# A change to a kernel

A Trainium2 kernel in Tile for eight cores. Each change is traced through the code before it is run; then its result is given, and at the end why.

## The inputs

From the reference program:

~~~python
D_MODEL = 1024
BATCH = 1
SEQ = 1024
DEPTH = 2
N_META = 16
BLOCK = 128
MLA_HEADS = 4
Q_LORA = 256
KV_LORA = 256
QK_NOPE = 128
QK_ROPE = 64
QK_HEAD = QK_NOPE + QK_ROPE
V_HEAD = 128
MLA_WIDTH = MLA_HEADS * V_HEAD
RET_HEADS = 4
RET_HEAD = 128
RET_WIDTH = RET_HEADS * RET_HEAD
MIX_WIDTH = MLA_WIDTH + RET_WIDTH
IN_SIZES = (Q_LORA, KV_LORA, QK_ROPE, RET_WIDTH, RET_WIDTH, RET_WIDTH, RET_WIDTH)
N_IN = sum(IN_SIZES)
D_FF = -(-(8 * D_MODEL) // (3 * 256)) * 256
ROPE_BASE = 10000.0
EPS = 1e-6
NEG_INF = -1e30
kernel_name = "hybrid_mla_retention_swiglu"
_drawn_inputs = setup_float32
def setup_float32(seed: int = 0) -> dict:
    key = jax.random.key(0)
    ks = jax.random.split(key, 20)
    def w(k, shape, fan_in):
        return jax.random.normal(k, shape, jnp.float32) * fan_in ** -0.5
    def gain(k, shape):
        return 1.0 + 0.02 * jax.random.normal(k, shape, jnp.float32)
    return {
        "x": jax.random.normal(ks[0], (BATCH, SEQ, D_MODEL), jnp.float32),
        "meta_tokens": jax.random.normal(ks[1], (N_META, D_MODEL), jnp.float32),
        "attn_norm_g": gain(ks[2], (DEPTH, D_MODEL)),
        "w_in": w(ks[3], (DEPTH, D_MODEL, N_IN), D_MODEL),
        "q_a_norm_g": gain(ks[4], (DEPTH, Q_LORA)),
        "w_q_b": w(ks[5], (DEPTH, Q_LORA, MLA_HEADS * QK_HEAD), Q_LORA),
        "kv_a_norm_g": gain(ks[6], (DEPTH, KV_LORA)),
        "w_kv_b": w(ks[7], (DEPTH, KV_LORA, MLA_HEADS * (QK_NOPE + V_HEAD)), KV_LORA),
        "q_norm_g": gain(ks[8], (DEPTH, QK_HEAD)),
        "k_norm_g": gain(ks[9], (DEPTH, QK_HEAD)),
        "mla_out_norm_g": gain(ks[10], (DEPTH, MLA_WIDTH)),
        "ret_norm_g": gain(ks[11], (DEPTH, RET_WIDTH)),
        "ret_norm_b": 0.02 * jax.random.normal(ks[12], (DEPTH, RET_WIDTH), jnp.float32),
        "w_out": w(ks[13], (DEPTH, MIX_WIDTH, D_MODEL), MIX_WIDTH),
        "ffn_norm_g": gain(ks[14], (DEPTH, D_MODEL)),
        "w_gate_up": w(ks[15], (DEPTH, D_MODEL, 2 * D_FF), D_MODEL),
        "w_down": w(ks[16], (DEPTH, D_FF, D_MODEL), D_FF),
    }
def setup_float32(seed=0):
    import zlib
    import numpy as np
    out = dict(_drawn_inputs(seed))
    spreads = {}
    factors = {'q_a_norm_g': 4.605,
     'q_norm_g': 4.995,
     'k_norm_g': 4.458,
     'mla_out_norm_g': 3.331,
     'ret_norm_g': 6.061,
     'ret_norm_b': 5.621,
     'ffn_norm_g': 3.393}
    for name, (base, spread) in spreads.items():
        noise = np.random.default_rng([zlib.crc32(name.encode()), seed]).standard_normal(out[name].shape)
        drawn = base * np.exp(spread * noise) if base else spread * noise
        out[name] = __import__('jax').numpy.asarray(drawn.astype(out[name].dtype))
    for name, factor in factors.items():
        out[name] = (out[name] * factor).astype(out[name].dtype)
    return out
def setup_inputs():
    return {k: jnp.asarray(v).astype(jnp.bfloat16) for k, v in setup_float32(0).items()}
~~~

## The kernel

This version passes the check below. Parts that the changes do not touch are left out, as marked.

~~~python
import ml_dtypes
import numpy as np
import concourse.bass as bass
import concourse.tile as tile
from concourse import mybir
from concourse.replica_groups import get_hbm_peer
F32 = mybir.dt.float32
BF = mybir.dt.bfloat16
FH = mybir.dt.float16
ACT = mybir.ActivationFunctionType
ALU = mybir.AluOpType
AX = mybir.AxisListType
ALL = ("core_a", "core_b", "hbm")
GROUPS = [list(range(8))]
T = 130
EPS = 1e-6
NEG = -1e30
def input_shard_spec():
    return {"x": (None, ALL, None), "meta_tokens": (ALL, None)}
def host_tables():
    gam = 1.0 - 2.0 ** (-5.0 - np.arange(4, dtype=np.float64))
    lg = np.log(gam)
# ... lines 23 to 30 left out
    def ang(dim, pos):
        inv = (10000.0 ** (-np.arange(0, dim, 2, dtype=np.float32) / np.float32(dim))).astype(np.float32)
        return (pos.astype(np.float32)[:, None] * inv[None, :]).astype(np.float32)
    for c in range(8):
# ... lines 35 to 37 left out
        rope[c, :, 0] = np.tile(np.cos(am).T, (4, 1))
        rope[c, :, 1] = np.tile(np.sin(am).T, (4, 1))
        rope[c, :, 2] = np.tile(np.cos(ar).T, (2, 1))
        rope[c, :, 3] = np.tile(np.sin(ar).T, (2, 1))
# ... lines 42 to 88 left out
def kernel(tc, ins, outs):
    nc = tc.nc
    V, S, G, P, SY = nc.vector, nc.scalar, nc.gpsimd, nc.tensor, nc.sync
# ... lines 92 to 96 left out
    with ExitStack() as st:
        cp = st.enter_context(tc.sbuf_pool(name="cst", bufs=1))
        wp = st.enter_context(tc.sbuf_pool(name="wts", bufs=1))
        ap_ = st.enter_context(tc.sbuf_pool(name="act", bufs=1))
        pp = st.enter_context(tc.psum_pool(name="ps", bufs=1))
        def mm(shape=(128, 512), dt=F32, n=None):
            return pp.tile(list(shape), dt, name="mm", tag="mm", bufs=8)
        SH = {"kh16": ("x16", 2), "rv16": ("x16", 2), "qh16": ("x16", 2), "rk_": ("rn", 1), "rqn": ("rn", 1), "sqn": ("sqn", 1),
              "sqn2": ("sqn", 1), "xt": ("b2k", 2), "mt": ("b2k", 2), "sq": ("b2k", 2), "om": ("b2k", 2), "hT": ("hg", 1), "identf": ("on", 2),
              "sS0": ("aa", 1), "sS1": ("hg", 1)}
        def act(name, shape, dt, bufs=1):
            tag, bufs = SH.get(name, (name, bufs))
            return ap_.tile(list(shape), dt, name=name, tag=tag, bufs=bufs)
        def bc(ap, shape):
            return ap.to_broadcast(list(shape))
        st.enter_context(tc.manual_schedule(engines={mybir.EngineType.PE, mybir.EngineType.Activation, mybir.EngineType.DVE, mybir.EngineType.SP}))
        ones = cp.tile([128, 768], BF, name="ones")
        S.dma_start(out=ones[:], in_=tabs["ones"][:, :])
        xt = act("xt", [128, 1024], BF)
        SY.dma_start(out=xt[:], in_=ins["x"][0])
        dum = cp.tile([128, 512], BF, name="dum")
        V.memset(dum[:], 0.0)
        epsc = cp.tile([128, 2], F32, name="epsc")
        V.memset(epsc[:, 0:1], EPS)
        V.memset(epsc[:, 1:2], 192 * EPS)
        def warm(n):
            pw = mm([128, 512])
            for i in range(n):
                P.matmul(pw[:], dum[:, 0:128], dum[:], start=True, stop=True)
        ga1 = cp.tile([16, 128], BF, name="ga1")
        SY.dma_start(out=ga1[:], in_=ins["attn_norm_g"].rearrange("l (k p) -> (l k) p", p=128))
        mt = act("mt", [2, 1024], BF)
        S.dma_start(out=mt[:], in_=ins["meta_tokens"][:, :])
        S.preload_act_table_set("natural_log_exp_and_others")
        rope = cp.tile([128, 4, T], F32, name="rope")
        G.dma_start(out=rope[:].rearrange("p a t -> p (a t)"), in_=tabs["rope"][bass.ds(pid * 128, 128), :])
        ga2 = cp.tile([12, 256], BF, name="ga2")
        V.memset(ga2[:], 0.0)
        gb = cp.tile([40, 128], BF, name="gb")
        off = {"k_norm_g": 8, "q_norm_g": 10}
        S.dma_start(out=ga2[0:4, 0:128], in_=ins["kv_a_norm_g"].rearrange("l (k p) -> (l k) p", p=128))
        SY.dma_start(out=ga2[8:10, 0:192], in_=ins["k_norm_g"][:, :])
        mats = cp.tile([128, 640], FH, name="mats")
        S.dma_start(out=mats[:], in_=tabs["mats"][:, :])
        pc = cp.tile([128, 172], F32, name="pc")
        G.dma_start(out=pc[:], in_=tabs["percore"][bass.ds(pid * 128, 128), :])
        mask = cp.tile([128, 1024], BF, name="mask")
        G.dma_start(out=mask[:], in_=tabs["mask"][bass.ds(pid * 128, 128), :])
        S.dma_start(out=ga2[4:8, 0:128], in_=ins["q_a_norm_g"].rearrange("l (k p) -> (l k) p", p=128))
        S.dma_start(out=ga2[10:12, 0:192], in_=ins["q_norm_g"][:, :])
        cst = cp.tile([128, 1536], FH, name="cst")
# ... lines 148 to 161 left out
        qrz = cp.tile([128, 4, T], FH, name="qrz")
        V.memset(qrz[:], 0.0)
        pmz2 = cp.tile([128, 2, 128], FH, name="pmz2")
        V.memset(pmz2[:], 0.0)
        qmz = cp.tile([128, 3, 4, 32], FH, name="qmz")
        V.memset(qmz[:], 0.0)
        sz = cp.tile([128, 2, 128], FH, name="sz")
        V.memset(sz[:], 0.0)
        mallv = cp.tile([128, 512], FH, name="mallv")
        G.memset(mallv[:], 0.0)
        diag = cp.tile([128, 32, 128], FH, name="diag")
        def gains(nm, g_, n, w_=1):
            gf = cp.tile([128, w_, n], F32, name=nm + "f")
# ... lines 175 to 182 left out
        h = cp.tile([128, 8, T], F32, name="h")
# ... lines 184 to 190 left out
        V.tensor_copy(out=h[:, 0:4, 0:128], in_=pst[0][:])
        S.copy(h[:, 4:8, 0:128], pst[1][:])
        V.tensor_copy(out=h[:, :, 128:130], in_=psm[:])
        GN = gains("ga1", ga1, 16)
        def ring(name, shape, tag="ring", bufs=7):
            return wp.tile(list(shape), BF, name=name, tag=tag, bufs=bufs)
        queue = []
        def wdma(out, in_, after=None):
            d = SY.dma_start(out=out, in_=in_)
            queue.append(d)
            if after is not None:
                tc.add_manual_dep(d.ins, after.ins.name, mybir.DependencyInfo(mybir.DependencyClass.Sync, mybir.DependencyReason.DATA),
                                  reason="behind the exchange")
            if len(queue) > 3:
                tc.add_manual_dep(d.ins, queue[-4].ins.name, mybir.DependencyInfo(mybir.DependencyClass.Sync, mybir.DependencyReason.DATA),
                                  reason="bounded queue")
        def wload(l):
            w = {"late": [], "later": []}
            win = ins["w_in"][l].rearrange("(k p) n -> p k n", p=128)
            wa = wp.tile([128, 8, 576], BF, name="wa", tag="wa", bufs=1)
            wdma(wa[:, :, 256:576], win[:, :, 256:576])
            wkv = wp.tile([128, 2, 1024], BF, name="wkv", tag="wkv", bufs=1)
            wdma(wkv[:], ins["w_kv_b"][l].rearrange("(k p) n -> p k n", p=128))
            wdma(wa[:, :, 0:256], win[:, :, 0:256])
            wq = wp.tile([128, 2, 768], BF, name="wq", tag="wq", bufs=1)
            w["a"], w["kv"], w["q"] = wa, wkv, wq
            for i, nm in ((1, "rk"), (2, "rv"), (0, "rq"), (3, "rg")):
                t = ring("w" + nm, [128, 8, 512])
                w[nm] = t
                def rload(k, after=None, t=t, i=i):
                    wdma(t[:, k:k + 4], win[:, k:k + 4, 576 + 512 * i:1088 + 512 * i], after)
                if l == 0 and nm != "rk":
                    w["late"] += [lambda after=None, f=rload: f(0, after), lambda after=None, f=rload: f(4, after)]
                    if nm == "rq":
                        w["late"].append(lambda after=None: wdma(cst[:], tabs["cst"][:, :]))
                else:
                    rload(0)
                    rload(4)
                if nm == "rk":
                    wqs = ins["w_q_b"][l].rearrange("(k p) (h d) -> p k h d", p=128, h=4)
                    for k in range(2):
                        wdma(wq[:, k, 0:512].rearrange("p (h d) -> p h d", h=4), wqs[:, k, :, 0:128])
                        wdma(wq[:, k, 512:768].rearrange("p (h d) -> p h d", h=4), wqs[:, k, :, 128:192])
            wo = ins["w_out"][l].rearrange("(k p) n -> p k n", p=128)
            for i in range(2):
                t = ring("wo%d" % i, [128, 4, 1024])
                w["o%d" % i] = t
                kk = 4 * i
                for k in (0, 2):
                    f = lambda after=None, t=t, k=k, kk=kk: wdma(t[:, k:k + 2], wo[:, kk + k:kk + k + 2, :])
                    if l == 0:
                        w["later"].append(f)
                    else:
                        f()
            return w
        def fload(l, w, after):
            tags = {"g5": ("kt", 1), "g6": ("vu", 2), "g7": ("vu", 2), "d4": ("kt", 1)}
            wg = ins["w_gate_up"][l].rearrange("(k p) n -> p k n", p=128)
            if l == 0:
                tags = {"g5": ("kt", 1), "d1": ("vu", 2), "d2": ("vu", 2)}
                for i in range(6):
                    n = 256 if i < 5 else 128
                    t = ring("wg%d" % i, [128, 8, 512], *tags.get("g%d" % i, ("ring", 7)))
                    wdma(t[:, :, 0:n], wg[:, :, bass.ds(half + 256 * i, n)], after if i == 0 else None)
# ... lines 255 to 283 left out
        def powm(o, i, eps):
            S.activation(o, i, ACT.Ln, bias=epsc[:, 0:1] if eps == EPS else epsc[:, 1:2])
            S.activation(o, o, ACT.Exp, scale=-0.5)
        GRP = ((0, 3), (3, 3), (6, 2))
        class Norm:
            def __init__(self, gain, TT):
                self.gain, self.TT = gain, TT
                self.hg = act("hg", [128, 8, T], F32)
                self.sq = act("sq", [128, 8, T], BF)
                self.ps = None
            def feed(self, a, n):
                S.activation(self.sq[:, a:a + n, 0:self.TT], h[:, a:a + n, 0:self.TT], ACT.Square)
            def sums(self, a, n):
                if self.ps is None:
                    self.ps = mm([128, T])
                for k in range(a, a + n):
                    P.matmul(self.ps[:, 0:self.TT], o1024, self.sq[:, k, 0:self.TT], start=k == 0, stop=k == 7)
            def scale(self, a, n, eng):
                eng.tensor_tensor(self.hg[:, a:a + n, 0:self.TT], h[:, a:a + n, 0:self.TT],
                                bc(self.gain[:, a:a + n].unsqueeze(2), [128, n, self.TT]), op=ALU.mult)
            def finish(self):
                TT = self.TT
# ... lines 306 to 314 left out
                return hn
        def lin(ps, w, c0, n, src, t0, t1):
            for k in range(8):
                P.matmul(ps, w[:, k, c0:c0 + n], src[:, k, t0:t1], start=k == 0, stop=k == 7)
# ... lines 319 to 326 left out
        for l in range(2):
            first = l == 0
            TQ = T if first else 128
            hn = na.finish()
            KT = wp.tile([128, 2, 8, 3, T], FH, name="KT", tag="kt", bufs=1)
            VA = wp.tile([128, 8, 512], FH, name="VA", tag="vu", bufs=2)
            UA = wp.tile([128, 8, 528], FH, name="UA", tag="vu", bufs=2)
            ko, qo = off["k_norm_g"], off["q_norm_g"]
            go, bo = off["ret_norm_g"] + 4 * l, off["ret_norm_b"] + 4 * l
            def two(t, j, TT):
                if isinstance(t, list):
                    return t[j][:, :, 0:TT]
                return t[:, j, 0:2 * T].rearrange("p (a t) -> p a t", a=2)[:, :, 0:TT]
            def linear(w_, nm_, TT, js, pb):
                for j in js:
                    for i in range(2):
                        lin(two(pb, j, TT)[:, i], w_[nm_], 256 * j + 128 * i, 128, hn, 0, TT)
# ... lines 344 to 371 left out
            if first:
                V.tensor_copy(out=ga2[:, 192:256], in_=ga2[:, 128:192])
                GA = gains("ga2", ga2, 12, 2)
# ... lines 375 to 419 left out
            def q_sum():
                for j in range(2):
                    psq = mm([128, 2, T])
                    for i in range(2):
                        P.matmul(psq[:, i, 0:TQ], o1, sqn2[:, 2 * j + i, 0:TQ], start=True, stop=False)
                        P.matmul(psq[:, i, 0:TQ], opar[i], sqr[:, j, 0:TQ], start=False, stop=True)
                    powm(rqn[:, 2 * j:2 * j + 2, 0:TQ], psq[:, :, 0:TQ], 192 * EPS)
# ... lines 427 to 474 left out
            with tc.collective(replica_groups=GROUPS, shared_outs=[KT[:], VA[:], mallv[:]], sems=4, stream="kv") as cc:
# ... lines 476 to 482 left out
                for j in range(2):
                    cc.wait_inc(cc.sems[j], inc[j], acquire=[KT[:, j]])
                cc.wait_inc(cc.sems[3], i3, acquire=[mallv[:]])
                cc.wait_inc(cc.sems[2], inc[2], acquire=[VA[:]])
            for i, f in enumerate(w["late"]):
                f(klast if i == 1 else None)
            def rk_lin(j):
                if j or first:
                    while len(prk) <= j:
                        prk.append(mm([128, 2, T]))
                    linear(w, "rk", T, (j,), prk)
            def rk_copy(j):
                S.copy(kh16[:, 2 * j:2 * j + 2, :], two(prk, j, T))
            def rot(src, j, TT):
                pr = mm([128, 2, T])
                for i in range(2):
                    P.matmul(pr[:, i, 0:TT], r128T, src[:, 2 * j + i, 0:TT], start=True, stop=True)
                return pr
# ... lines 501 to 507 left out
            def rv_lin(j):
                pv_ = mm([128, 2, T])
                for i in range(2):
                    lin(pv_[:, i], w["rv"], 256 * j + 128 * i, 128, hn, 0, T)
                S.copy(rv16[:, 2 * j:2 * j + 2, :], pv_[:])
# ... lines 513 to 515 left out
            def u_k():
                pkt = mm([128, 4, 128], FH)
                for i in range(4):
                    P.transpose(pkt[:, i, :], kh[:, i, 0:128], ident)
                V.tensor_tensor(kz[:], pkt[:], bc(zeta.unsqueeze(2), [128, 4, 128]), op=ALU.mult)
# ... lines 521 to 528 left out
            def u_send():
# ... lines 530 to 533 left out
                with tc.collective(replica_groups=GROUPS, shared_outs=[UA[:]], sems=1, stream="u") as cc:
                    i2 = cc.remote_dma_broadcast_einops(UA[:], usend[:], remote_sem=cc.sems[0], repeat="R p f -> S p R f")
                    cc.wait_inc(cc.sems[0], i2, acquire=[UA[:]])
                for i, f in enumerate(w["later"]):
                    f(ucp if i == 0 else None)
# ... lines 539 to 543 left out
            srt = act("srt", [128, 4, 128], FH)
            def rq_lin(j):
                ps = mm([128, 2, T])
                for i in range(2):
                    lin(ps[:, i, 0:TQ], w["rq"], 256 * j + 128 * i, 128, hn, 0, TQ)
                S.copy(qh16[:, 2 * j:2 * j + 2, 0:TQ], ps[:, :, 0:TQ])
            def rq_rot(j):
                pr = rot(qh16, j, TQ)
                t1 = act("t1", [128, 2, T], F32, bufs=2)
                t2 = act("t2", [128, 2, T], F32, bufs=2)
                (V if first else G).tensor_tensor(t1[:, :, 0:TQ], qh16[:, 2 * j:2 * j + 2, 0:TQ], bc(rope[:, 2:3, 0:TQ], [128, 2, TQ]), op=ALU.mult)
                V.tensor_tensor(t2[:, :, 0:TQ], pr[:, :, 0:TQ], bc(rope[:, 3:4, 0:TQ], [128, 2, TQ]), op=ALU.mult)
                V.tensor_tensor(qh[:, 2 * j:2 * j + 2, 0:TQ], t1[:, :, 0:TQ], t2[:, :, 0:TQ], op=ALU.add)
                G.tensor_tensor(qx[:, 2 * j:2 * j + 2], qh[:, 2 * j:2 * j + 2, 0:128], xi.rearrange("p (h t) -> p h t", h=4)[:, 2 * j:2 * j + 2],
                                op=ALU.mult)
            def rg_lin(j):
                ps = mm([128, 2, T])
                for i in range(2):
                    lin(ps[:, i, 0:TQ], w["rg"], 256 * j + 128 * i, 128, hn, 0, TQ)
                return lambda: V.tensor_scalar(sg[:, 2 * j:2 * j + 2, 0:TQ], ps[:, :, 0:TQ], -40.0, None, op0=ALU.max)
            def silu_gate(j):
                th = act("th", [128, 2, T], F32, bufs=2)
                sj = sg[:, 2 * j:2 * j + 2, 0:TQ]
                S.activation(th[:, :, 0:TQ], sj, ACT.Exp, scale=-1.0)
                S.activation(th[:, :, 0:TQ], th[:, :, 0:TQ], ACT.Ln, bias=1.0)
                S.activation(th[:, :, 0:TQ], th[:, :, 0:TQ], ACT.Exp, scale=-1.0)
                G.tensor_tensor(sj, th[:, :, 0:TQ], sj, op=ALU.mult)
                G.tensor_tensor(sgb[:, 2 * j:2 * j + 2, 0:TQ], sj, bc(GB[:, bo + 2 * j:bo + 2 * j + 2].unsqueeze(2), [128, 2, TQ]), op=ALU.mult)
                G.tensor_tensor(sj, sj, bc(GB[:, go + 2 * j:go + 2 * j + 2].unsqueeze(2), [128, 2, TQ]), op=ALU.mult)
            def inner():
                psr = mm([128, 4, 128])
                for i in range(4):
                    P.matmul(psr[:, i, :], kh[:, i, 0:128], qh[:, i, 0:128], start=True, stop=True)
                V.tensor_tensor(srt[:], psr[:], dec.rearrange("p (h t) -> p h t", h=4), op=ALU.mult)
# ... lines 578 to 585 left out
            hd = {}
            def metascores(j):
                psm_ = mm([128, 2, 16])
                for i in range(2):
                    hh = 2 * j + i
                    P.matmul(psm_[:, i, :], qn[:, hh, 0:128], KT[:, j, :, i, 128:130], start=True, stop=False)
                    P.matmul(psm_[:, i, :], qrz[:, hh, 0:128], KT[:, j, :, 2, 128:130], start=False, stop=True)
                V.tensor_reduce(mx[:, 2 * j:2 * j + 2], psm_[:], axis=AX.X, op=ALU.max)
                S.copy(smm[:, 2 * j:2 * j + 2], psm_[:])
            def scores(hh):
                mh = act("mh", [128, 2], F32, bufs=2)
                sS = act("sS%d" % (hh % 2), [128, 1024], F32)
                for a in range(2):
                    pS = mm([128, 512])
                    P.matmul(pS[:], qn[:, hh, 0:128], KT[:, hh // 2, 4 * a:4 * a + 4, hh % 2, 0:128], start=True, stop=False)
                    P.matmul(pS[:], qrz[:, hh, 0:128], KT[:, hh // 2, 4 * a:4 * a + 4, 2, 0:128], start=False, stop=True)
                    V.tensor_tensor_reduce(out=sS[:, 512 * a:512 * a + 512], in0=pS[:], in1=mask[:, 512 * a:512 * a + 512], scale=1.0,
                                           scalar=mx[:, hh:hh + 1], op0=ALU.add, op1=ALU.max, accum_out=mh[:, a:a + 1])
                V.tensor_scalar(nb[:, hh:hh + 1], mh[:, 1:2], mh[:, 0:1], -sc, op0=ALU.max, op1=ALU.mult)
                hd["S", hh] = sS
            def probs(hh):
                pr_ = act("pr_", [128, 1024], FH, bufs=2)
                S.activation(pr_[:], hd["S", hh][:], ACT.Exp, bias=nb[:, hh:hh + 1], scale=sc, accum_out=ssum[:, hh:hh + 1])
                S.activation(pmz2[:, hh % 2, 0:16], smm[:, hh, :], ACT.Exp, bias=nb[:, hh:hh + 1], scale=sc, accum_out=ssum[:, 4 + hh:5 + hh])
                s_ = ssum[:, hh:hh + 1]
                hd["P", hh] = pr_
            def turn(hh):
                pT = mm([128, 8, 128], FH)
                for i in range(8):
                    P.transpose(pT[:, i, :], hd["P", hh][:, 128 * i:128 * i + 128], ident)
                pX = mm([128, 128], FH)
                P.transpose(pX[:], pmz2[:, hh % 2, :], ident)
                pt = act("pt", [128, 8, 128], FH, bufs=2)
                V.tensor_copy(out=pt[:], in_=pT[:])
                ptm = act("ptm", [128, 128], FH, bufs=2)
                V.tensor_copy(out=ptm[:], in_=pX[:])
                hd["T", hh] = (pt, ptm)
            def values(hh):
                pt, ptm = hd["T", hh]
                hd["O", hh] = mm([128, 128])
                po = hd["O", hh][:]
                P.matmul(po, ptm[:], mallv[:, 128 * hh:128 * hh + 128], start=True, stop=False)
                for i in range(8):
                    P.matmul(po, pt[:, i, :], VA[:, i, 128 * hh:128 * hh + 128], start=False, stop=i == 7)
            def rms_rows(po_, l2, ss, nm):
# ... lines 631 to 636 left out
                return o
            def on_a(hh):
                s_ = ssum[:, hh:hh + 1]
                V.tensor_tensor(s_, s_, ssum[:, 4 + hh:5 + hh], op=ALU.add)
                V.tensor_scalar(oss[:, 4 + hh:5 + hh], s_, s_, EPS, op0=ALU.mult, op1=ALU.mult)
                hd["N", hh] = rms_rows(hd["O", hh][:], oss[:, 4 + hh:5 + hh], oss[:, hh:hh + 1], "on")
            def yout(hh):
                pY = mm([128, 128], FH)
                P.transpose(pY[:], hd["N", hh][:], ident)
                S.activation(y[:, hh, 0:128], pY[:], ACT.Copy, scale=GB[:, mo + hh:mo + hh + 1])
            def stack(src, nm, n=128):
                ps = mm([128, 128])
                for hh in range(4):
                    P.matmul(ps[:], reph[0:n, 128 * hh:128 * hh + 128], src[0:n, 128 * hh:128 * hh + 128], start=hh == 0, stop=hh == 3)
                b = act(nm, [128, 128], FH)
                V.tensor_copy(out=b[:], in_=ps[:])
                return b
            def gnorm(po_, nh, nm):
                st_ = act("gst", [128, 4, 6], F32, bufs=2)
                mv = act("gmv", [128, 4, 2], F32, bufs=2)
                for i in range(nh):
                    V.bn_stats(st_[:, i, :], po_[:, i, :])
                for i in range(nh):
                    V.bn_aggr(mv[:, i, :], st_[:, i, :])
                powm(mv[:, 0:nh, 1], mv[:, 0:nh, 1], EPS)
                def done():
                    V.scalar_tensor_tensor(mv[:, 0:nh, 0], mv[:, 0:nh, 0], -1.0, mv[:, 0:nh, 1], op0=ALU.mult, op1=ALU.mult)
                    o = act(nm, [128, 4, 128], FH)
                    for i in range(nh):
                        if i % 2 == 0:
                            V.tensor_scalar(o[:, i, :], po_[:, i, :], mv[:, i, 1:2], mv[:, i, 0:1], op0=ALU.mult, op1=ALU.add)
                        else:
                            S.activation(o[:, i, :], po_[:, i, :], ACT.Identity, scale=mv[:, i, 1:2], bias=mv[:, i, 0:1])
                    return o
                return done
            def metatok():
                um = act("um", [128, 2, 4, 16], FH)
                for i in range(2):
                    V.tensor_copy(out=um[:, i].rearrange("p h (r t) -> p h r t", r=8),
                                  in_=UA[:, :, 512 + 8 * i:520 + 8 * i].rearrange("p r (h t) -> p h r t", h=4))
                hd["um"] = um
                pmt = mm([16, 8, 128], FH)
                for i in range(8):
                    P.transpose(pmt[:, i, :], um[:, i // 4, i % 4, :], ident)
                kvm = act("kvm", [16, 8, 128], FH)
                V.tensor_copy(out=kvm[:], in_=pmt[:])
                hd["kvm"] = kvm
            def metastate():
                kvm = hd["kvm"]
                pu0 = mm([128, 4, 128])
                for i in range(4):
                    P.matmul(pu0[:, i, :], kvm[:, i, :], kvm[:, 4 + i, :], start=True, stop=True)
                u0 = act("u0", [128, 4, 128], FH)
                S.copy(u0[:], pu0[:])
                return u0
            def state_a(i0, i1):
                if i0 == 0:
                    hd["st"] = mm([128, 4, 128])
                for i in range(i0, i1):
                    for c in range(7):
                        P.matmul(hd["st"][:, i, :], diag[:, 4 * c + 4 + i, :], UA[:, c, 128 * i:128 * i + 128], start=i == 0 and c == 0, stop=False)
            def state_b(u0):
                for i in range(4):
                    P.matmul(hd["st"][:, i, :], diag[:, i, :], u0[:, i, :], start=False, stop=i == 3)
                sst = act("sst", [128, 4, 128], FH)
                S.copy(sst[:, 0:2], hd["st"][:, 0:2])
                V.tensor_copy(out=sst[:, 2:4], in_=hd["st"][:, 2:4])
                return sst
            def cross(sst):
                por = mm([128, 4, 128])
                for i in range(4):
                    P.matmul(por[:, i, :], srt[:, i, :], rv[:, i, :], start=True, stop=False)
                    P.matmul(por[:, i, :], qx[:, i, :], sst[:, i, :], start=False, stop=True)
                return gnorm(por, 4, "orn")
            def yret(orn):
                prT = mm([128, 4, 128], FH)
                for i in range(4):
                    P.transpose(prT[:, i, :], orn[:, i, :], ident)
                tt = act("tt", [128, 4, 128], F32)
                V.tensor_tensor(tt[:], prT[:], sg[:, :, 0:128], op=ALU.mult)
                V.tensor_tensor(y[:, 4:8, 0:128], tt[:], sgb[:, :, 0:128], op=ALU.add)
            def mq_scores():
                for i, src in enumerate((qn, qrz)):
                    G.tensor_copy(out=qmz[:, i, :, 0:2], in_=src[:, :, 128:130])
                qm = [qmz[:, i].rearrange("p h i -> p (h i)") for i in range(2)]
                pm_ = mm([128, 4, 16])
                for hh in range(4):
                    P.matmul(pm_[:, hh, :], qm[0], KT[:, hh // 2, :, hh % 2, 128:130], start=True, stop=False)
                    P.matmul(pm_[:, hh, :], qm[1], KT[:, hh // 2, :, 2, 128:130], start=False, stop=True)
                smq = act("smq", [128, 64], F32)
                mq = act("mq", [128, 2], F32)
                V.tensor_tensor(smq[:], pm_[:].rearrange("p h k -> p (h k)"), mmask, op=ALU.add)
                V.tensor_reduce(mq[:, 0:1], smq[:], axis=AX.X, op=ALU.max)
                V.tensor_scalar(mq[:, 1:2], mq[:, 0:1], -sc, None, op0=ALU.mult)
                sume = act("sume", [128, 3], F32)
                S.activation(sz[:, 0, 0:64], smq[:], ACT.Exp, bias=mq[:, 1:2], scale=sc, accum_out=sume[:, 0:1])
                V.tensor_scalar(sume[:, 1:2], sume[:, 0:1], sume[:, 0:1], EPS, op0=ALU.mult, op1=ALU.mult)
                hd["sume"] = sume
            def mq_mla():
                vst = stack(mallv, "vst")
                pzt = mm([128, 128], FH)
                P.transpose(pzt[:], sz[:, 0, :], ident)
                szt = act("szt", [128, 128], FH, bufs=2)
                V.tensor_copy(out=szt[:], in_=pzt[:])
                pom = mm([128, 128])
                P.matmul(pom[:], szt[:], vst[:], start=True, stop=True)
                sume = hd["sume"]
                hd["onm"] = rms_rows(pom[:], sume[:, 1:2], sume[:, 2:3], "onm")
            def mq_mla_y():
                pmT = mm([128, 128], FH)
                P.transpose(pmT[:], hd["onm"][:], ident)
                v0 = pmT[:].rearrange("p (h i) -> p h i", h=4)
                V.tensor_tensor(y[:, 0:4, 128:130], v0[:, :, 0:2], bc(GB[:, mo:mo + 4].unsqueeze(2), [128, 4, 2]), op=ALU.mult)
            def mq_ret():
                G.tensor_copy(out=qmz[:, 2, :, 0:2], in_=qh[:, :, 128:130])
                prm = mm([128, 64])
                P.matmul(prm[:], qmz[:, 2].rearrange("p h i -> p (h i)"), hd["um"][:, 0].rearrange("p h k -> p (h k)"), start=True, stop=True)
                V.tensor_tensor(sz[:, 1, 0:64], prm[:], mdec, op=ALU.mult)
                rst = stack(hd["kvm"][:, 4:8].rearrange("p a f -> p (a f)"), "rst", 16)
                pzt = mm([128, 128], FH)
                P.transpose(pzt[:], sz[:, 1, :], ident)
                szt = act("szt", [128, 128], FH, bufs=2)
                V.tensor_copy(out=szt[:], in_=pzt[:])
                pom = mm([128, 1, 128])
                P.matmul(pom[:, 0, :], szt[:], rst[:], start=True, stop=True)
                return gnorm(pom, 1, "orm")
            def mq_ret_y(orm):
                pmT = mm([128, 128], FH)
                P.transpose(pmT[:], orm[:, 0, :], ident)
                v1 = pmT[:].rearrange("p (h i) -> p h i", h=4)
                tm = act("tm", [128, 4, 2], F32)
                V.tensor_tensor(tm[:], v1[:, :, 0:2], sg[:, :, 128:130], op=ALU.mult)
                V.tensor_tensor(y[:, 4:8, 128:130], tm[:], sgb[:, :, 128:130], op=ALU.add)
            def acc3():
                return [mm([128, 3, T]) for g in range(3)]
            pg3 = []
            def wout(ks, gs=(0, 1, 2)):
                if not pg3:
                    pg3.extend(acc3())
                for g in gs:
                    o0, n = GRP[g]
                    for k in ks:
                        for i in range(n):
                            oc = o0 + i
                            wt = w["o%d" % (k // 4)][:, k % 4]
                            P.matmul(pg3[g][:, i, 0:TQ], wt[:, 128 * oc:128 * oc + 128], y[:, k, 0:TQ], start=k == 0 and i == 0,
                                     stop=k == 7 and i == n - 1)
            if first:
                q_sum()
                rk_lin(0)
                q_norm(0, qt)
                rk_copy(0)
                rk_lin(1)
# ... lines 790 to 793 left out
                GB = gains("gb", gb, 40)
                warm(4)
            else:
                q_lin()
# ... lines 798 to 809 left out
                u_v()
                rq_lin(0)
                u_send()
                rq_lin(1)
                rq_rot(0)
                rq_rot(1)
                rg_lin(0)()
                silu_gate(0)
            metascores(0)
            scores(0)
            scores(1)
            probs(0)
            if not first:
                g1 = rg_lin(1)
            metascores(1)
            scores(2)
            probs(1)
            if first:
                u_k()
                rv_lin(0)
                turn(0)
                rv_lin(1)
                scores(3)
                u_v()
                values(0)
                probs(2)
                u_send()
                turn(1)
                probs(3)
                on_a(0)
                turn(2)
                values(1)
                on_a(1)
                rq_lin(0)
                mq_scores()
                turn(3)
                values(2)
                on_a(2)
                rq_lin(1)
                yout(0)
                mq_mla()
                rq_rot(0)
                values(3)
                rg_lin(0)()
                on_a(3)
                rq_rot(1)
                rg_lin(1)()
                silu_gate(0)
                yout(1)
                yout(2)
                inner()
                silu_gate(1)
                warm(2)
                metatok()
                state_a(0, 2)
                u0 = metastate()
                state_a(2, 4)
                mq_mla_y()
                sst = state_b(u0)
                yout(3)
            else:
                turn(0)
                scores(3)
                values(0)
                probs(2)
                turn(1)
                probs(3)
                on_a(0)
                turn(2)
                values(1)
                on_a(1)
                g1()
                metatok()
                turn(3)
                silu_gate(1)
                values(2)
                on_a(2)
                inner()
                state_a(0, 2)
                u0 = metastate()
                yout(0)
                state_a(2, 4)
                values(3)
                yout(1)
                sst = state_b(u0)
                on_a(3)
                yout(2)
            gn = cross(sst)
            if first:
                gm = mq_ret()
            wout((0, 1))
            if not first:
                yout(3)
            orn = gn()
            if first:
                orm = gm()
            wout((2, 3))
            yret(orn)
            if first:
                mq_ret_y(orm)
            warm(3)
            nf = Norm(GB[:, off["ffn_norm_g"] + 8 * l:off["ffn_norm_g"] + 8 * l + 8], TQ)
            warm(2)
            for g, (o0, n) in enumerate(GRP):
                wout((4, 5, 6, 7), (g,))
                V.tensor_tensor(h[:, o0:o0 + n, 0:TQ], h[:, o0:o0 + n, 0:TQ], pg3[g][:, 0:n, 0:TQ], op=ALU.add)
                nf.feed(o0, n)
                if g < 2:
                    nf.scale(o0, n, (G, V)[g])
            warm(3)
            for o0, n in GRP:
                nf.sums(o0, n)
            hf = nf.finish()
            aa = act("aa", [128, 22, T], BF)
            def gate_up(src, i, c0, n):
                pg = mm([128, 2, T])
                pu_ = mm([128, 2, T])
                for j in range(n):
                    lin(pg[:, j, 0:TQ], w["g%d" % i], 128 * j, 128, src, 0, TQ)
                for j in range(n):
                    lin(pu_[:, j, 0:TQ], w["g%d" % i], 256 + 128 * j, 128, src, 0, TQ)
                th = act("th", [128, 2, T], F32, bufs=2)
                tanh = S.activation(th[:, 0:n, 0:TQ], pg[:, 0:n, 0:TQ], ACT.Tanh, scale=0.5)
                tg = act("tg", [128, 2, T], F32, bufs=2)
                V.scalar_tensor_tensor(tg[:, 0:n, 0:TQ], th[:, 0:n, 0:TQ], 1.0, pg[:, 0:n, 0:TQ], op0=ALU.add, op1=ALU.mult)
                V.tensor_tensor(aa[:, c0:c0 + n, 0:TQ], pu_[:, 0:n, 0:TQ], tg[:, 0:n, 0:TQ], op=ALU.mult)
                return tanh
            if not first:
                for i in range(11):
                    gate_up(hf, i, 2 * i, 2)
                break
            def to_peer(pairs, stream):
                with tc.collective(replica_groups=GROUPS, shared_outs=[o for o, i_ in pairs], sems=len(pairs), stream=stream) as cc:
                    for arm in tc.SwitchCoreId([mybir.EngineType.Pool], n=128):
                        to = get_hbm_peer(arm.pa)
                        for q, (o, i_) in enumerate(pairs):
                            cc.remote_dma(o, i_, remote_sem=cc.sems[q], pid=to.peer_pid, routing_id=to.peer_routing_id,
                                          dma_engine_mask=to.peer_dma_mask)
                    for q, (o, i_) in enumerate(pairs):
                        cc.wait_inc(cc.sems[q], 16, acquire=[o])
            hfp = act("hfp", [128, 8, T], FH)
            yrecv = act("yrecv", [128, 8, T], FH)
            to_peer([(hfp[:], hf[:])], "p")
            for src, c0 in ((hf, 0), (hfp, 11)):
                for i in range(3):
                    gate_up(src, i, c0 + 2 * i, 2)
            for i in range(3, 6):
                for src, c0 in ((hfp, 11), (hf, 0)):
                    last_tanh = gate_up(src, i, c0 + 2 * i, 2 if i < 5 else 1)
            pre = S.preload_act_table_set("natural_log_exp_and_others")
            tc.add_manual_dep(pre.ins, last_tanh.ins.name, mybir.DependencyInfo(mybir.DependencyClass.NoSync, mybir.DependencyReason.DATA),
                              reason="table order")
            w2 = wload(1)
            def down(acc, g, c0):
                o0, n = GRP[g]
                for k in range(11):
                    for i in range(n):
                        P.matmul(acc[g][:, i, :], w["d%d" % (k // 4)][:, k % 4, 128 * (o0 + i):128 * (o0 + i) + 128], aa[:, c0 + k, :],
                                 start=k == 0 and i == 0, stop=k == 10 and i == n - 1)
            ysend = act("y", [128, 8, T], FH)
            pgp = acc3()
            for g, (o0, n) in enumerate(GRP):
                down(pgp, g, 11)
                V.tensor_scalar(ysend[:, o0:o0 + n, :], pgp[g][:, 0:n, :], 0.5, None, op0=ALU.mult)
            to_peer([(yrecv[:, o0:o0 + n, :], ysend[:, o0:o0 + n, :]) for o0, n in GRP], "q")
            na = Norm(GN[:, 8:16], T)
# ... lines 976 to 987 left out
            w = w2
        identf = act("identf", [128, 128], F32)
        V.tensor_copy(out=identf[:], in_=identb)
        hT = act("hT", [128, 1024], F32)
        for a in range(2):
            pf = mm([128, 4, 128])
            for k in range(4):
                P.transpose(pf[:, k, :], h[:, 4 * a + k, 0:128], identf[:])
            S.copy(hT[:, 512 * a:512 * a + 512], pf[:].rearrange("p a f -> p (a f)"))
        ev = [wp.tile([128, 2, 8, 256], BF, name="ev0", tag="wa", bufs=1), wp.tile([128, 2, 8, 256], BF, name="ev1", tag="vu", bufs=2)]
        om = act("om", [128, 4, 256], BF)
        pieces = [(0, 0, 256), (1, 0, 256), (2, 0, 256), (3, 0, 128), (3, 128, 128)]
        for q, c0, n in pieces:
            pd = mm([128, n])
            for k in range(22):
                a = 22 * q + k
                P.matmul(pd[:], aa[:, k, 0:128], w["d%d" % (a // 16)][:, a % 16, c0:c0 + n], start=k == 0, stop=k == 21)
            V.scalar_tensor_tensor(om[:, q, c0:c0 + n], pd[:], 0.5, hT[:, 256 * q + c0:256 * q + c0 + n], op0=ALU.mult, op1=ALU.add)
        evf = [ev[q // 2][:, q % 2].rearrange("p r f -> p (r f)")[:, 8 * c0:8 * c0 + 8 * n].rearrange("p (r f) -> p r f", r=8) for q, c0, n in pieces]
        with tc.collective(replica_groups=GROUPS, shared_outs=evf, sems=5, stream="o") as cc:
            inc = [cc.remote_dma_broadcast_einops(evf[i], om[:, q, c0:c0 + n], remote_sem=cc.sems[i], repeat="R p f -> S p R f")
                   for i, (q, c0, n) in enumerate(pieces)]
            for i in range(5):
                cc.wait_inc(cc.sems[i], inc[i], acquire=[evf[i]])
        for i, (q, c0, n) in enumerate(pieces):
            SY.dma_start(out=out[0].rearrange("(r p) f -> p r f", p=128)[:, :, 256 * q + c0:256 * q + c0 + n], in_=evf[i])
~~~

## The check

Each version is built for the chip and then run in the instruction-level simulator with its race detector on. The run must end, and the outputs must be finite and agree with the reference within bounds. A version can fail by a data race, a semaphore race, a deadlock, NaN or inf, wrong values, a read of memory that it has not written, or a refusal by the build. The simulator fills memory that was never written with NaN and refuses most reads of bytes that still belong to an earlier tile. Tile gives a tile its slot at its first write; tiles of one tag take their slots in the order in which the code first writes them, while other ready work may be reordered; a deadlock over slots is found when the kernel is built.

## Change 1, to the kernel above

~~~diff
--- before.py
+++ after.py
@@ -102,14 +102,14 @@
         def mm(shape=(128, 512), dt=F32, n=None):
             return pp.tile(list(shape), dt, name="mm", tag="mm", bufs=8)
         SH = {"kh16": ("x16", 2), "rv16": ("x16", 2), "qh16": ("x16", 2), "rk_": ("rn", 1), "rqn": ("rn", 1), "sqn": ("sqn", 1),
-              "sqn2": ("sqn", 1), "xt": ("b2k", 2), "mt": ("b2k", 2), "sq": ("b2k", 2), "om": ("b2k", 2), "hT": ("hg", 1), "identf": ("on", 2),
+              "sqn2": ("sqn", 1), "xt": ("b2k", 2), "mt": ("b2k", 2), "sq": ("b2k", 2), "om": ("b2k", 2), "hT": ("hg", 1), "identf": ("tt", 1), "onm": ("onm", 1), "on": ("on", 4),
               "sS0": ("aa", 1), "sS1": ("hg", 1)}
         def act(name, shape, dt, bufs=1):
             tag, bufs = SH.get(name, (name, bufs))
             return ap_.tile(list(shape), dt, name=name, tag=tag, bufs=bufs)
         def bc(ap, shape):
             return ap.to_broadcast(list(shape))
-        st.enter_context(tc.manual_schedule(engines={mybir.EngineType.PE, mybir.EngineType.Activation, mybir.EngineType.DVE, mybir.EngineType.SP}))
+        st.enter_context(tc.manual_schedule(engines={mybir.EngineType.PE, mybir.EngineType.Activation, mybir.EngineType.DVE, mybir.EngineType.SP, mybir.EngineType.Pool}))
         ones = cp.tile([128, 768], BF, name="ones")
         S.dma_start(out=ones[:], in_=tabs["ones"][:, :])
         xt = act("xt", [128, 1024], BF)
@@ -237,7 +237,7 @@
                 w["o%d" % i] = t
                 kk = 4 * i
                 for k in (0, 2):
-                    f = lambda after=None, t=t, k=k, kk=kk: wdma(t[:, k:k + 2], wo[:, kk + k:kk + k + 2, :])
+                    f = lambda after=None, t=t, k=k, kk=kk: wdma(t[:, k:k + 2], wo[:, kk + k:kk + k + 2, :], after)
                     if l == 0:
                         w["later"].append(f)
                     else:
@@ -672,12 +672,16 @@
             def metatok():
                 um = act("um", [128, 2, 4, 16], FH)
                 for i in range(2):
-                    V.tensor_copy(out=um[:, i].rearrange("p h (r t) -> p h r t", r=8),
+                    G.tensor_copy(out=um[:, i].rearrange("p h (r t) -> p h r t", r=8),
                                   in_=UA[:, :, 512 + 8 * i:520 + 8 * i].rearrange("p r (h t) -> p h r t", h=4))
                 hd["um"] = um
+            def metaturn():
+                um = hd["um"]
                 pmt = mm([16, 8, 128], FH)
                 for i in range(8):
                     P.transpose(pmt[:, i, :], um[:, i // 4, i % 4, :], ident)
+                return pmt
+            def metacopy(pmt):
                 kvm = act("kvm", [16, 8, 128], FH)
                 V.tensor_copy(out=kvm[:], in_=pmt[:])
                 hd["kvm"] = kvm
@@ -710,9 +714,9 @@
                 return gnorm(por, 4, "orn")
             def yret(orn):
                 prT = mm([128, 4, 128], FH)
+                tt = act("tt", [128, 4, 128], F32)
                 for i in range(4):
                     P.transpose(prT[:, i, :], orn[:, i, :], ident)
-                tt = act("tt", [128, 4, 128], F32)
                 V.tensor_tensor(tt[:], prT[:], sg[:, :, 0:128], op=ALU.mult)
                 V.tensor_tensor(y[:, 4:8, 0:128], tt[:], sgb[:, :, 0:128], op=ALU.add)
             def mq_scores():
@@ -738,6 +742,9 @@
                 P.transpose(pzt[:], sz[:, 0, :], ident)
                 szt = act("szt", [128, 128], FH, bufs=2)
                 V.tensor_copy(out=szt[:], in_=pzt[:])
+                hd["mq"] = szt, vst
+            def mq_mla_o():
+                szt, vst = hd["mq"]
                 pom = mm([128, 128])
                 P.matmul(pom[:], szt[:], vst[:], start=True, stop=True)
                 sume = hd["sume"]
@@ -752,13 +759,16 @@
                 prm = mm([128, 64])
                 P.matmul(prm[:], qmz[:, 2].rearrange("p h i -> p (h i)"), hd["um"][:, 0].rearrange("p h k -> p (h k)"), start=True, stop=True)
                 V.tensor_tensor(sz[:, 1, 0:64], prm[:], mdec, op=ALU.mult)
-                rst = stack(hd["kvm"][:, 4:8].rearrange("p a f -> p (a f)"), "rst", 16)
+                hd["rst"] = stack(hd["kvm"][:, 4:8].rearrange("p a f -> p (a f)"), "rst", 16)
+            def mq_ret_t():
                 pzt = mm([128, 128], FH)
                 P.transpose(pzt[:], sz[:, 1, :], ident)
                 szt = act("szt", [128, 128], FH, bufs=2)
                 V.tensor_copy(out=szt[:], in_=pzt[:])
+                hd["mr"] = szt
+            def mq_ret_o():
                 pom = mm([128, 1, 128])
-                P.matmul(pom[:, 0, :], szt[:], rst[:], start=True, stop=True)
+                P.matmul(pom[:, 0, :], hd["mr"][:], hd["rst"][:], start=True, stop=True)
                 return gnorm(pom, 1, "orm")
             def mq_ret_y(orm):
                 pmT = mm([128, 128], FH)
@@ -770,6 +780,7 @@
             def acc3():
                 return [mm([128, 3, T]) for g in range(3)]
             pg3 = []
+            ko = (0, 1, 2, 3, 4, 5, 6, 7)
             def wout(ks, gs=(0, 1, 2)):
                 if not pg3:
                     pg3.extend(acc3())
@@ -779,8 +790,8 @@
                         for i in range(n):
                             oc = o0 + i
                             wt = w["o%d" % (k // 4)][:, k % 4]
-                            P.matmul(pg3[g][:, i, 0:TQ], wt[:, 128 * oc:128 * oc + 128], y[:, k, 0:TQ], start=k == 0 and i == 0,
-                                     stop=k == 7 and i == n - 1)
+                            P.matmul(pg3[g][:, i, 0:TQ], wt[:, 128 * oc:128 * oc + 128], y[:, k, 0:TQ], start=k == ko[0] and i == 0,
+                                     stop=k == ko[-1] and i == n - 1)
             if first:
                 q_sum()
                 rk_lin(0)
@@ -819,12 +830,10 @@
             scores(0)
             scores(1)
             probs(0)
-            if not first:
-                g1 = rg_lin(1)
-            metascores(1)
-            scores(2)
-            probs(1)
             if first:
+                metascores(1)
+                scores(2)
+                probs(1)
                 u_k()
                 rv_lin(0)
                 turn(0)
@@ -837,76 +846,89 @@
                 turn(1)
                 probs(3)
                 on_a(0)
+                rq_lin(0)
                 turn(2)
                 values(1)
                 on_a(1)
-                rq_lin(0)
-                mq_scores()
+                rq_lin(1)
+                rq_rot(0)
                 turn(3)
                 values(2)
                 on_a(2)
-                rq_lin(1)
+                g0 = rg_lin(0)
+                rq_rot(1)
+                mq_scores()
+                g0()
+                values(3)
+                on_a(3)
+                silu_gate(0)
+                metatok()
+                g1 = rg_lin(1)
+                pmt = metaturn()
+                inner()
+                mq_mla()
+                metacopy(pmt)
                 yout(0)
-                mq_mla()
-                rq_rot(0)
-                values(3)
-                rg_lin(0)()
-                on_a(3)
-                rq_rot(1)
-                rg_lin(1)()
-                silu_gate(0)
+                u0 = metastate()
+                g1()
+                state_a(0, 4)
+                silu_gate(1)
+                mq_mla_o()
                 yout(1)
+                sst = state_b(u0)
+                mq_ret()
                 yout(2)
-                inner()
-                silu_gate(1)
-                warm(2)
+                gn = cross(sst)
+                mq_mla_y()
+                mq_ret_t()
+                yout(3)
+                wout((0, 1))
+                gm = mq_ret_o()
+                wout((2,))
+                orn = gn()
+                orm = gm()
+                wout((3,))
+                yret(orn)
+                mq_ret_y(orm)
+            else:
+                g1 = rg_lin(1)
+                metascores(1)
                 metatok()
-                state_a(0, 2)
-                u0 = metastate()
-                state_a(2, 4)
-                mq_mla_y()
-                sst = state_b(u0)
-                yout(3)
-            else:
+                scores(2)
+                probs(1)
+                pmt = metaturn()
                 turn(0)
                 scores(3)
+                metacopy(pmt)
                 values(0)
+                u0 = metastate()
                 probs(2)
                 turn(1)
+                inner()
+                state_a(0, 4)
                 probs(3)
+                sst = state_b(u0)
                 on_a(0)
                 turn(2)
                 values(1)
+                g1()
+                gn = cross(sst)
                 on_a(1)
-                g1()
-                metatok()
+                silu_gate(1)
                 turn(3)
-                silu_gate(1)
                 values(2)
                 on_a(2)
-                inner()
-                state_a(0, 2)
-                u0 = metastate()
+                orn = gn()
                 yout(0)
-                state_a(2, 4)
                 values(3)
                 yout(1)
-                sst = state_b(u0)
+                wout((0,))
                 on_a(3)
+                yret(orn)
+                wout((1,))
                 yout(2)
-            gn = cross(sst)
-            if first:
-                gm = mq_ret()
-            wout((0, 1))
-            if not first:
                 yout(3)
-            orn = gn()
-            if first:
-                orm = gm()
-            wout((2, 3))
-            yret(orn)
-            if first:
-                mq_ret_y(orm)
+                wout((2, 3))
             warm(3)
             nf = Norm(GB[:, off["ffn_norm_g"] + 8 * l:off["ffn_norm_g"] + 8 * l + 8], TQ)
             warm(2)
@@ -929,11 +951,10 @@
                 for j in range(n):
                     lin(pu_[:, j, 0:TQ], w["g%d" % i], 256 + 128 * j, 128, src, 0, TQ)
                 th = act("th", [128, 2, T], F32, bufs=2)
-                tanh = S.activation(th[:, 0:n, 0:TQ], pg[:, 0:n, 0:TQ], ACT.Tanh, scale=0.5)
+                S.activation(th[:, 0:n, 0:TQ], pg[:, 0:n, 0:TQ], ACT.Tanh, scale=0.5)
                 tg = act("tg", [128, 2, T], F32, bufs=2)
                 V.scalar_tensor_tensor(tg[:, 0:n, 0:TQ], th[:, 0:n, 0:TQ], 1.0, pg[:, 0:n, 0:TQ], op0=ALU.add, op1=ALU.mult)
                 V.tensor_tensor(aa[:, c0:c0 + n, 0:TQ], pu_[:, 0:n, 0:TQ], tg[:, 0:n, 0:TQ], op=ALU.mult)
-                return tanh
             if not first:
                 for i in range(11):
                     gate_up(hf, i, 2 * i, 2)
@@ -955,10 +976,8 @@
                     gate_up(src, i, c0 + 2 * i, 2)
             for i in range(3, 6):
                 for src, c0 in ((hfp, 11), (hf, 0)):
-                    last_tanh = gate_up(src, i, c0 + 2 * i, 2 if i < 5 else 1)
-            pre = S.preload_act_table_set("natural_log_exp_and_others")
-            tc.add_manual_dep(pre.ins, last_tanh.ins.name, mybir.DependencyInfo(mybir.DependencyClass.NoSync, mybir.DependencyReason.DATA),
-                              reason="table order")
+                    gate_up(src, i, c0 + 2 * i, 2 if i < 5 else 1)
+            S.preload_act_table_set("natural_log_exp_and_others")
             w2 = wload(1)
             def down(acc, g, c0):
                 o0, n = GRP[g]
@@ -996,7 +1015,7 @@
             S.copy(hT[:, 512 * a:512 * a + 512], pf[:].rearrange("p a f -> p (a f)"))
         ev = [wp.tile([128, 2, 8, 256], BF, name="ev0", tag="wa", bufs=1), wp.tile([128, 2, 8, 256], BF, name="ev1", tag="vu", bufs=2)]
         om = act("om", [128, 4, 256], BF)
-        pieces = [(0, 0, 256), (1, 0, 256), (2, 0, 256), (3, 0, 128), (3, 128, 128)]
+        pieces = [(q, 0, 256) for q in range(4)]
         for q, c0, n in pieces:
             pd = mm([128, n])
             for k in range(22):
@@ -1004,10 +1023,10 @@
                 P.matmul(pd[:], aa[:, k, 0:128], w["d%d" % (a // 16)][:, a % 16, c0:c0 + n], start=k == 0, stop=k == 21)
             V.scalar_tensor_tensor(om[:, q, c0:c0 + n], pd[:], 0.5, hT[:, 256 * q + c0:256 * q + c0 + n], op0=ALU.mult, op1=ALU.add)
         evf = [ev[q // 2][:, q % 2].rearrange("p r f -> p (r f)")[:, 8 * c0:8 * c0 + 8 * n].rearrange("p (r f) -> p r f", r=8) for q, c0, n in pieces]
-        with tc.collective(replica_groups=GROUPS, shared_outs=evf, sems=5, stream="o") as cc:
+        with tc.collective(replica_groups=GROUPS, shared_outs=evf, sems=4, stream="o") as cc:
             inc = [cc.remote_dma_broadcast_einops(evf[i], om[:, q, c0:c0 + n], remote_sem=cc.sems[i], repeat="R p f -> S p R f")
                    for i, (q, c0, n) in enumerate(pieces)]
-            for i in range(5):
+            for i in range(4):
                 cc.wait_inc(cc.sems[i], inc[i], acquire=[evf[i]])
         for i, (q, c0, n) in enumerate(pieces):
             SY.dma_start(out=out[0].rearrange("(r p) f -> p r f", p=128)[:, :, 256 * q + c0:256 * q + c0 + n], in_=evf[i])
~~~

### Trace

1. The hunks, in order.
 - `SH`: `identf` moves to tag `tt` (1 slot), `on` gets 4 slots, `onm` gets 1. `manual_schedule` gains Pool.
 - The `wo` lambda forwards `after`.
 - `metatok` copies on G and is split into `metatok`/`metaturn`/`metacopy`. In `yret` the `tt` call moves up.
 - `mq_mla` and `mq_ret` are split, passing tiles through `hd`.
 - A new `ko` tuple gives `wout` its start and stop.
 - Both schedules are reordered.
 - The tanh dependency is dropped.
 - Output pieces go from 5 to 4, and semaphores from 5 to 4.

2. Tags. `on` in layer 0: `on_a(0)`, `on_a(1)`, `on_a(2)`, `on_a(3)` all precede `yout(0)`, so four tiles live at once, and `SH` gives four. Layer 1 runs `on_a(0..2)`, `yout(0)`, `yout(1)`, `on_a(3)`, `yout(2)`, `yout(3)`, at most three live. Bytes: the tag was 2 x 512 (`identf` F32 [128,128]); if `on` is FH it is now 4 x 256, the same. The allocation inside `rms_rows` is left out. `identf` needs 512 bytes of the 2048-byte `tt` slot and is written after layer 1's `yret`, whose last `tt` read is earlier on the same DVE order. Moving the `tt` call does nothing, since the slot comes at the first write.

3. Does Pool in fixed order make a cycle? Pool work printed includes the collectives with their `wait_inc`, `rq_rot`'s `qx`, `silu_gate`, `qmz` copies, `um`, `nf.scale`. Each core issues its sends before the corresponding waits: `i2 = cc.remote_dma_broadcast_einops(...)` comes before `cc.wait_inc(cc.sems[0], i2, ...)`, and the send needs only work written earlier. Later Pool work, such as `qmz` in `mq_scores`, is needed only by code written after it. A cycle would need a wait on something written later, and none is printed. How the builder orders collective signals internally is left open.

4. The `after` argument: `f(ucp if i == 0 else None)` now puts a Sync edge from the first `wo0` load to `ucp`. The line making `ucp` is left out, but the name is already used there before the loop, and the edge points backwards. SP's next loads are weights; no producer of `ucp` reads `wo0` before `wout`. No cycle follows.

5. `um` on Pool: it reads `UA` (SBUF, FH) and writes `um` (SBUF). The Trainium skill (GPSIMD Engine Reference) forbids Pool PSUM, and lists `tensor_copy`; both operands have three free dims. That page also warns that consecutive Pool instructions do not synchronise the cores. Does it bite here? The copy stays on its own partitions, and its cross-engine readers, `metaturn` on PE and `mq_ret`'s matmul, get Tile's semaphores. `UA` is acquired by `cc.wait_inc(..., acquire=[UA[:]])` in `u_send`, written earlier in both layers.

6. PSUM banks, 8 slots of `mm`, layer 0. `values(0)` to `on_a(0)` holds one. `g0` spans `rq_rot(1)` and `mq_scores`: two live. `g1` is held while `pmt` is open, and `inner` then `mq_mla` take one at a time: three. `state_a(0,4)` holds `st` over `mq_mla_o` and `yout(1)`. `cross` holds `por`; `wout((0,1))` adds three; `mq_ret_o` adds `pom`: five. `gn()` and `gm()` free two before `yret`.

7. Layer 1: `g1` is held from `rg_lin(1)` to `g1()`. With `pmt` and the two banks of `turn(0)`, four are live; then `g1`, O0 and `st` with a transient are four. After `cross`, `por` with `turn(3)` is three; O3 with three of `pg3` is four plus a transient. `g1` outlives eight later tiles, so strict rotation would stick; but slots come from a free pool, and no more than eight are ever live, so the order has a free slot each time.

8. SBUF slots. `pr_` (2): `turn(0)` precedes `probs(2)` and `turn(1)` precedes `probs(3)` in both. `pt` (2): in layer 0 `turn(2)` follows `values(0)`, `turn(3)` follows `values(1)`. `sS0` in `aa`: `scores(2)` follows `probs(0)`; `sS1` in `hg`: `scores(3)` follows `probs(1)`. `szt` (2): one from `mq_mla`, one from `mq_ret_t`. `gst`/`gmv` (2): `cross` and `mq_ret_o`, both finished by `gn()` and `gm()`. `x16`: `kh16`, `rv16`, `qh16` keep their first-write order; `rq_lin(0)` moves ahead of `turn(2)` but stays behind `u_send`.

9. Who writes before each moved read? Layer 0: `rq_rot(0)` and `rq_rot(1)` precede `inner`; `metacopy` precedes `metastate` and `mq_ret`; `mq_scores` precedes `mq_mla` (`sz[:, 0]`) and `mq_mla_o` (`sume`); `mq_ret` sets `hd["rst"]` and `mq_ret_t` sets `hd["mr"]` before `mq_ret_o`. `wout((0, 1))` needs 130 columns of `y`: `yout(0..3)` and `mq_mla_y` come first. Layer 1 uses 128 columns: `yout(0)` before `wout((0,))`, `yout(1)` before `wout((1,))`, `yout(2)` and `yout(3)` before `wout((2, 3))`, and `yret` before `wout((4,5,6,7), (g,))`. `silu_gate(1)` precedes `yret` in both.

10. Accumulation. For each group the first matmul is k = 0, i = 0 with `start`, the last k = 7, i = n - 1 with `stop`; the order 0,1,2,3,4..7 holds in both layers. The Trainium skill (PSUM) says a later group's first matmul finds clear bits and overwrites, so i = 1, 2 start cleanly. In `state_a(0, 4)` `start` is set only at i = 0, c = 0; i = 3 ends in `state_b` with `stop`; `u0` is written before.

11. Is `ko` corrupted? The loop top sets `ko = off["k_norm_g"]`; the tuple replaces it after the kv collective, when KT's keys have been normalised and sent. `q_norm`, called later, is left out; `qo` stays intact for it. The next layer resets `ko`. A late use in an unseen line cannot be judged.

12. Table preload and output. ACT is in the manual list, so the preload stays behind the last tanh as written. Pieces q = 0..3 with n = 256: `evf[q]` spans 0:2048 of `ev[q // 2][:, q % 2]`, 8 x 256, matching `om[:, q, 0:256]`. Four semaphores, each waited once with `inc[i]`; output columns 0, 256, 512, 768 cover 1024.

13. No fault was found. The riskiest new access is `on_a(3)`'s fourth live `on` tile, closed by `"on": ("on", 4)`; next is the fixed Pool order around the collectives, where every printed wait looks backward. The forecast is a pass, with the residual doubt on unseen `q_norm` and `rms_rows`.

Verdict before the run: it passes the check (chance of passing: 82 in 100).

### Result

The version passed the check.

## Why change 1 passed

A near version deadlocked:

~~~text
concourse.bass_interp.DeadlockException: Deadlock detected!
Tile on_851 (needed by I-852, InstActivation from kernel.py::636) is waiting for a slot of tag 'on' (without tag= or offset=, a tile's tag is its name) of pool 'act' (bufs=2); all of that tag's slots are held by on_740, on_791.
Tile wd0_707 (needed by I-708, InstDMACopy from kernel.py::199) is waiting for a slot of tag 'ring' of pool 'wts' (bufs=7); all of that tag's slots are held by wg0_689, wg1_692, wg2_695, wg3_698, wg4_701, wo0_216, wo1_217.
If the tiles on a line above must be live at the same time, raise bufs= for their tag or give some of them another tag.
[cut]
~~~

From that version to this one:

~~~diff
--- before.py
+++ after.py
@@ -103,5 +103,5 @@
             return pp.tile(list(shape), dt, name="mm", tag="mm", bufs=8)
         SH = {"kh16": ("x16", 2), "rv16": ("x16", 2), "qh16": ("x16", 2), "rk_": ("rn", 1), "rqn": ("rn", 1), "sqn": ("sqn", 1),
-              "sqn2": ("sqn", 1), "xt": ("b2k", 2), "mt": ("b2k", 2), "sq": ("b2k", 2), "om": ("b2k", 2), "hT": ("hg", 1), "identf": ("on", 2),
+              "sqn2": ("sqn", 1), "xt": ("b2k", 2), "mt": ("b2k", 2), "sq": ("b2k", 2), "om": ("b2k", 2), "hT": ("hg", 1), "identf": ("tt", 1), "onm": ("onm", 1), "on": ("on", 4),
               "sS0": ("aa", 1), "sS1": ("hg", 1)}
         def act(name, shape, dt, bufs=1):
~~~

Layer 0 was the weak place. The new order runs `on_a(0)`, `on_a(1)`, `on_a(2)`, `on_a(3)` before `yout(0)`, the first reader of an `on` tile, so four are live. `"on": ("on", 4)` gives each a slot.

The near version had `bufs=2`. Its message says on_851, needed by the activation I-852, waits while on_740 and on_791 hold both slots; likely these are `on_a(2)`, `on_a(0)` and `on_a(1)`. ACT order is fixed, so `mq_scores`' `Exp` into `sz[:, 0, 0:64]` stands behind I-852. PE must pass `mq_mla`'s transpose of `sz` before reaching `yout(0)`, which alone frees on_740. That closes the cycle (likely; the message prints only the tiles). wd0_707 is likely downstream: two of its ring slots, wo0_216 and wo1_217, await `wout`.

The kernel before the change also had `on_a(2)` before `yout(0)`. There only `rq_lin(1)` stood between them, and its matmuls need nothing from ACT work behind `on_a(2)`, so PE could reach `yout(0)` and free a slot.

The deciding rule comes from the check's text and the message: a tile takes its slot at its first write, and waits while all slots of its tag are held. `identf` moved to `tt`, after `yret`'s last use of it.

On a chip. No chip run of this version is shown, and a pass in the simulator leaves that open.

The trace in hindsight. The forecast was right. Step 2 decided it: four live `on` tiles in layer 0, four slots; layer 1 needs at most three. Step 13 names the same line, though with two slots the third tile is already stuck.

Step 3, "the collectives with their `wait_inc`" as Pool work, is false: by default `wait_inc` executes nothing and holds no engine.

Step 4, "the name is already used there before the loop", is not supported by the print: the only printed use of `ucp` is inside the loop, `f(ucp if i == 0 else None)`, and lines 530 to 533 are left out.

Step 2's byte sum and step 11 rested on left-out `rms_rows` and `q_norm`, and step 4 on the unseen line that makes `ucp`. The pass settles these in the simulator: space suffices, and neither `ko` nor `ucp` breaks the run.

To carry over. When a reorder puts more producers of one tag ahead of the first consumer, count the live tiles against `bufs`, and check whether an instruction queued before that consumer needs work queued behind the blocked producer.
